# A change to a kernel

A Trainium2 kernel in Tile. Each change is traced through the code before it is run; then its result is given, and at the end why.

## The inputs

From the reference program:

~~~python
D_MODEL = 1024
BATCH = 1
SEQ = 128
DEPTH = 2
DEC_BATCH = 1
DEC_SEQ = 512
PAST_LEN = 256
GRID_W = 64
HEAD_DIM = 64
N_HEADS = D_MODEL // HEAD_DIM
KV_HEADS = N_HEADS // 4
ATT_WIDTH = N_HEADS * HEAD_DIM
KV_WIDTH = KV_HEADS * HEAD_DIM
ROPE_FREQS = HEAD_DIM // 4
ROPE_THETA = 10000.0
Q_BLOCK = 128
GLA_HEADS = 4
GLA_DK = D_MODEL // 2 // GLA_HEADS
GLA_DV = D_MODEL // GLA_HEADS
GLA_QK_WIDTH = GLA_HEADS * GLA_DK
GLA_V_WIDTH = GLA_HEADS * GLA_DV
GATE_RANK = 16
GATE_NORM = 16.0
GLA_CHUNK = 64
N_KEYS = 128
N_EXPERTS = N_KEYS * N_KEYS
PEER_HEADS = 8
PEER_TOPK = 16
PEER_QDIM = 256
PEER_HALF = PEER_QDIM // 2
PEER_BLOCK = 128
ALPHA = (2.0 * DEPTH) ** 0.25
BETA = (8.0 * DEPTH) ** -0.25
LN_EPS = 1e-5
RMS_EPS = 1e-6
IN_SIZES = (ATT_WIDTH, KV_WIDTH, KV_WIDTH, GLA_QK_WIDTH, GLA_QK_WIDTH, GLA_V_WIDTH, GLA_V_WIDTH, 2 * GATE_RANK, 2 * D_MODEL)
IN_SPLITS = tuple(int(s) for s in np.cumsum(IN_SIZES)[:-1])
IN_WIDTH = int(sum(IN_SIZES))
~~~

The reference program's inputs, by name, type and shape:

~~~text
x_prompt: float32 [1, 128, 1024]
x_sample: float32 [1, 512, 1024]
cache_k: float32 [1, 2, 256, 4, 64]
cache_v: float32 [1, 2, 256, 4, 64]
state_gla: float32 [1, 2, 2, 4, 128, 256]
c: float32 [1, 1024]
c_ctx: float32 [1024]
ada_w: float32 [2, 1024, 6144]
ada_b: float32 [2, 6144]
w_in: float32 [2, 1024, 6688]
q_norm: float32 [2, 64]
k_norm: float32 [2, 64]
gate_w2: float32 [2, 2, 16, 512]
gate_b: float32 [2, 2, 512]
gla_norm: float32 [2, 256]
w_attn_o: float32 [2, 1024, 1024]
w_gla_o: float32 [2, 1024, 1024]
w_out: float32 [2, 1024, 1024]
ln1_g: float32 [2, 1024]
ln1_b: float32 [2, 1024]
ln2_g: float32 [2, 1024]
ln2_b: float32 [2, 1024]
peer_wq: float32 [2, 1024, 2048]
peer_sub_keys: float32 [2, 2, 128, 128]
peer_u: float32 [2, 16384, 1024]
peer_v: float32 [2, 16384, 1024]
~~~

## The kernel

This version passes the check below. Parts that the changes do not touch are left out, as marked.

~~~python
from contextlib import ExitStack, nullcontext
import concourse.bass as bass
import concourse.tile as tile
from concourse import mybir
from concourse._compat import with_exitstack
F32 = mybir.dt.float32
I32 = mybir.dt.int32
U32 = mybir.dt.uint32
BF16 = mybir.dt.bfloat16
AF = mybir.ActivationFunctionType
OP = mybir.AluOpType
AX = mybir.AxisListType
PSUM = bass.MemoryType.PSUM
DRAM = bass.MemoryType.DRAM
F32R = mybir.dt.float32r
L = 2
D = 1024
ND = D // 128
SP, SS, PAST = 128, 512, 256
H, G, HD = 16, 4, 64
GH, DK, DV = 4, 128, 256
CH = 64
NK = 128
PH, TOPK = 8, 16
NSLOT = PH * TOPK
ALPHA = (2.0 * L) ** 0.25
LN_EPS = 1e-5
RMS_EPS = 1e-6
CW = 256
# ... lines 30 to 53 stand in the diff
LN1G, LN1B, LN2G, LN2B = range(4)
W_K, W_V, W_Q, W_GMA, W_GQK, W_GV, W_GO, W_GMG = 0, 1, 2, 6, 10, 14, 18, 22
@with_exitstack
def kernel_body(ctx: ExitStack, tc, xp, xs, ck, cv, st, cond, adaw, adab, win, wglr,
                              nrm, w2, gb, gn, wao, wgo, wout, lnp, wq, sk, pu, put, pv, rope, cst, msk,
                              yp, ys, nk_out, nv_out, ns_out):
    nc = tc.nc
    def sided(tr):
        side = ("right", "left")[tr]
        return lambda name: tc.tile_pool(name=name + str(tr), bufs=1, side=side, reuse_waits="tile")
    def opener(stack, tr):
        mk = sided(tr)
        return lambda name: stack.enter_context(mk(name))
    pool = lambda name, **k: ctx.enter_context(tc.tile_pool(name=name, bufs=1, **k))
    consts = pool("consts")
    lay = pool("lay")
    sm = pool("sm")
    dram = pool("dram", space=DRAM)
    ps = pool("ps", space=PSUM)
# ... lines 73 to 81 stand in the diff
    nc.vector.tensor_copy(keys, wide)
    def psb(name):
        return ps.tile([128, 1024], F32, tag="big", bufs=2, name=name)
    def psm(name, tr=0):
        return ps.tile([128, 512], F32, tag=f"mm{tr}", bufs=2, name=name)
    cnt = [0]
    def evac(out, in_, scale=None):
        cnt[0] += 1
        if cnt[0] % 2:
            if scale is None:
                nc.scalar.activation(out, in_, AF.Copy)
            else:
                nc.scalar.activation(out, in_, AF.Copy, scale=scale)
        elif scale is None:
            nc.vector.tensor_copy(out, in_)
        else:
            nc.vector.tensor_scalar(out, in_, scale, None, op0=OP.mult)
# ... lines 99 to 103 left out
    nc.scalar.activation(csil, condt, AF.Tanh, scale=0.5)
# ... lines 105 to 107 left out
    class Weights:
        def __init__(self, pool_, split, bufs):
            self.pool, self.split, self.bufs = pool_, split, bufs
        def __call__(self, src):
            raw, h, lo = [], [], []
            for i in range(2):
                r = self.pool.tile([128, 4, CW], F32, tag="w", bufs=self.bufs, name="w")
                nc.sync.dma_start(r, src[:, 4 * i:4 * i + 4, :])
                raw.append(r)
                if not self.split:
                    continue
                wh = self.pool.tile([128, 4, CW], F32R, tag="wh", bufs=3, name="wh")
                nc.scalar.activation(wh, r, AF.Copy)
                wl = self.pool.tile([128, 4, CW], F32R, tag="wl", bufs=3, name="wl")
                (nc.vector, nc.gpsimd)[i].tensor_sub(wl, r, f32(wh))
                h.append(wh)
                lo.append(wl)
            if not self.split:
                return [lambda j: raw[j // 4][:, j % 4, :]]
            return [lambda j: h[j // 4][:, j % 4, :], lambda j: lo[j // 4][:, j % 4, :]]
# ... lines 128 to 131 left out
    def accumulate(out, mk):
        n = len(mk)
        for i, (lt, rt) in enumerate(mk):
            nc.tensor.matmul(out, lt, rt, start=(i == 0), stop=(i == n - 1))
    def ada(l, vs, W):
        p = lp[l]
        for v in vs:
            mp = psm("modp")
            m3 = mp[:, 0:2 * ND].rearrange("p (c s) -> p c s", s=2)
            def turn(t, mr):
                for k in range(2):
                    nc.tensor.transpose(m3[:, 2 * t + k, :], mr[:, k * 128:(k + 1) * 128], ident[0:2, 0:2])
            late = None
            for t in range(4):
                w = W(adaw[l, 4 * v + t])
                rp = psm("modr")
                accumulate(rp[0:2, 0:CW], [(csil[:, j, :], w[0](j)) for j in range(ND)])
                mr = lay.tile([2, CW], F32, tag="mr", bufs=2, name="mr")
                nc.vector.tensor_copy(mr, rp[0:2, 0:CW])
                if late:
                    turn(*late)
                late = t, mr
                yield 3.5
            turn(*late)
            mod = lay.tile([128, ND, 2], F32, tag=f"mod{v}", bufs=2, name="mod")
            nc.vector.tensor_add(mod, m3, p["adb"][:, ND * v:ND * v + ND, None].to_broadcast([128, ND, 2]))
            if v in (SCALE1, SCALE2):
                nc.vector.tensor_scalar(mod, mod, 1.0, None, op0=OP.add)
            elif v == GATE1:
                nc.vector.tensor_scalar(mod, mod, 0.5, None, op0=OP.mult)
            p["mod", v] = mod
            if v in (SHIFT1, SCALE1):
                continue
            rp = psm("rowp")
            nc.tensor.transpose(rp[0:2 * ND, 0:128], mod.rearrange("p c s -> p (c s)"), ident)
            rows = lay.tile([2 * ND, 128], F32, tag="rows", bufs=2, name="rows")
            nc.vector.tensor_copy(rows, rp[0:2 * ND, 0:128])
            rowd = dram.tile([2 * ND, 128], F32, name=f"rowd{l}{v}")
            nc.sync.dma_start(rowd, rows)
            p["row", v] = rowd
        yield 0.5
# ... lines 173 to 195 left out
        nc.sync.dma_start(t, bass.AP(tensor=lnp.tensor, offset=lnp.offset + (l * 4 + k) * D, ap=[[0, 128], [1, D]]))
# ... lines 197 to 202 left out
        nc.vector.tensor_scalar(yi, x.bitcast(I32), 1, None, op0=OP.arith_shift_right)
        nc.vector.tensor_scalar(yi, yi, -1.0, float(0x5F3759DF), op0=OP.mult, op1=OP.add)
        nc.vector.tensor_scalar(x, x, -0.5, None, op0=OP.mult)
        for _ in range(3):
# ... lines 207 to 213 left out
    last_gather = {}
    x_dram, x1_dram, h2_dram, tops = {}, {}, {}, {}
# ... lines 216 to 219 left out
    def mixer(tr, l, W):
        nb = (1, 4)[tr]
        T = nb * 128
# ... lines 223 to 226 left out
        nkc = (1, 6)[tr]
        KEYS = nkc * 128
        split = W.split
        XD = F32R if split else F32
        def xtiles(pl, name):
            if not split:
                return [pl.tile([128, ND, T], F32, name=name)]
            return [pl.tile([128, ND, T], F32R, name=name + "h"), pl.tile([128, ND, T], F32R, name=name + "l")]
# ... lines 235 to 272 left out
        x1_dram[tr, l], h2_dram[tr, l] = x1d, h2d
        ys_ = ExitStack()
        if tr == 0:
            yT = xtiles(opener(ys_, 0)("yT"), "yT")
        hs = ExitStack()
        hp = opener(hs, tr)("hT")
        hT = xtiles(hp, "hT")
        jg = off // 64
        with mkp("ld") as ld:
            for b in range(nb):
                x = ld.tile([128, D], F32, tag="x", bufs=1 + tr, name="x")
                nc.sync.dma_start(x, x_rows(tr, l, b))
                v = ld.tile([128, ND, 128], F32, tag="v", bufs=2, name="v") if split else hT[0]
                for j0 in range(0, ND, jg):
                    xt = ptile("xt")
# ... lines 288 to 296 stand in the diff
        with mkp("gla") as gl:
            reset = gl.tile([128, T], F32, name="reset")
            nc.sync.dma_start(reset, cst[:, 128:128 + T])
            masks = gl.tile([128, 2, 128], U32, name="masks")
            nc.sync.dma_start(masks, msk)
            amat = []
            for d in range(2):
                amat.append(gl.tile([128, nb, 128], F32, name=f"amat{d}"))
# ... lines 305 to 307 left out
            if split:
                wg = gl.tile([128, ND, 32], F32R, name="wgh")
                wgl = gl.tile([128, ND, 32], F32R, name="wgl")
# ... lines 311 to 379 left out
            def scan(h):
# ... lines 381 to 385 left out
                for d in range(2):
                    t = psm("A", tr)
                    for b in range(nb):
                        sl = slice(b * 128, (b + 1) * 128)
# ... lines 390 to 404 left out
                for n_ in range(ncb):
                    last = n_ == ncb - 1
                    for d in range(2):
                        cc = (n_, ncb - 1 - n_)[d]
                        b, hf = divmod(cc, 2)
# ... lines 410 to 437 left out
                for b in range(nb):
                    sl = sg[:, b * DV:(b + 1) * DV]
# ... lines 440 to 455 left out
        with mkp("att") as at:
# ... lines 457 to 466 left out
                sq = at.tile([128, nb * CW], F32, tag="pr", bufs=2, name="sq")
# ... lines 468 to 475 left out
            def place(n, q, b, kd):
                src = n[:, b * 4:(b + 1) * 4, :]
                out = kd[:, :, 0, :]
                if tr == 0:
                    nc.vector.tensor_mul(out, src, p["nrm"][:, None, 2 * q, :].to_broadcast([128, 4, HD]))
                else:
# ... lines 482 to 484 left out
                    r4 = rt[:, 2 * q + 1, b].rearrange("p (a s f) -> p a s f", a=2, s=2)
                    for s in range(2):
                        nc.vector.tensor_mul(t5[:, :, :, s, :], s5[:, :, :, 1 - s, :],
                                             r4[:, None, :, s, :].to_broadcast([128, 4, 2, 16]))
                    nc.vector.tensor_mul(src, src, rt[:, None, 2 * q, b, :].to_broadcast([128, 4, HD]))
# ... lines 490 to 496 stand in the diff
            def put_k(kd, kc):
                t3 = transposed(kd).rearrange("p (g k) -> p g k", g=G)
                dst = kT[:, :, kc * 128:(kc + 1) * 128]
                if not split:
                    evac(dst, t3)
                    return
                nc.scalar.activation(dst, t3, AF.Copy)
                nc.vector.tensor_sub(dst[64:128], t3[64:128], f32(dst[64:128]))
            def new_kd():
                return at.tile([128, G, 2, HD], F32, tag="kd", bufs=2, name="kd")
            n = head_norm(proj(W(win[l, W_K]), hT), 1.0 / HD, RMS_EPS)
# ... lines 508 to 529 left out
            def prep(g, b):
# ... lines 531 to 535 left out
                t3 = transposed(qd).rearrange("p (k t) -> p k t", k=4)
# ... lines 537 to 539 left out
                if split:
                    q.append(at.tile([128, 4, 128], F32R, tag="ql", bufs=2, name="ql"))
# ... lines 542 to 544 left out
            def heads(g, b):
                q = qn[g, b]
                po = psm("po", tr)
                rs = sm.tile([128, 4], F32, tag="rs", bufs=3, name="rs")
                for hh in range(4):
                    s = ptile("s")
                    for k0 in range(0, KEYS, 512):
                        k1 = min(KEYS, k0 + 512)
                        if split:
                            accumulate(s[:, k0:k1], [(q_[:, hh, :], kT[:, g, k0:k1]) for q_ in q])
                        else:
                            accumulate(s[:, k0:k1], [(q[0][0:64, hh, :], kT[0:64, g, k0:k1])])
                    nm = sm.tile([128, 1], F32, tag="nm", bufs=4, name="nm")
# ... lines 558 to 567 stand in the diff
                nc.vector.reciprocal(rs, rs)
# ... lines 569 to 575 stand in the diff
                ae = at.tile([128, 2, 128], F32, tag="ao", bufs=2, name="ae")
                evac(ae, t[:, 0:256].rearrange("p (k t) -> p k t", k=2))
                nc.sync.dma_start(aod[2 * g:2 * g + 2, :, b * 128:(b + 1) * 128].rearrange("k p t -> p k t"), ae)
            gbs = [(g, b) for g in range(G) for b in range(nb)]
            yield from prep(*gbs[0])
            for i, gb_ in enumerate(gbs):
                if i + 1 < len(gbs):
                    yield from prep(*gbs[i + 1])
                yield from heads(*gb_)
        def gated(name, wg_, wo_, srcd, first, yT=None):
            with mkp(name) as mx:
                src = load_xT(mx, "gx", srcd)
                for i in range(4):
                    ts = [ptile("gt") for _ in range(2)]
                    w = W(win[l, wg_ + i])
# ... lines 591 to 620 left out
        with mkp("out") as op:
# ... lines 622 to 626 left out
            def spare(name):
                if tr == 0:
                    return W.pool.tile([128, D], F32, tag="w", bufs=W.bufs, name=name)
                return op.tile([128, D], F32, tag="h2", bufs=2, name=name)
# ... lines 631 to 644 left out
            with mkp("yo") as yo:
                gate = load_mod(yo.tile([128, D], F32, name="gate"), l, GATE1, c)
                for i in range(4):
                    sl = slice(i * CW, (i + 1) * CW)
# ... lines 649 to 658 left out
            hp = opener(hs, tr)("h2T")
            h2T = xtiles(hp, "h2T")
            with mkp("ln") as ln:
# ... lines 662 to 670 left out
                for b in range(nb):
                    rb, xb = r[:, b, :], x[:, b, :]
                    nc.scalar.activation(rb, rb, AF.Identity, scale=rstd[:, b:b + 1], bias=nmu[:, b:b + 1])
                    h2 = spare("h2")
# ... lines 675 to 680 left out
                    for j0 in range(0, ND, jg):
# ... lines 682 to 685 left out
                        t3 = t.rearrange("p (j t) -> p j t", j=jg)
# ... lines 687 to 704 left out
            hs.close()
        if tr == 0:
            ys_.close()
    def top16(v, i, src, n):
        nc.vector.max(v[:, 0:8], src)
        nc.vector.max_index(i[:, 0:8], v[:, 0:8], src)
        wk = sm.tile([128, NK], F32, tag="wk", bufs=2, name="wk")
        nc.vector.match_replace(wk[:, 0:n], v[:, 0:8], src, -3.0e38)
        nc.vector.max(v[:, 8:16], wk[:, 0:n])
        nc.vector.max_index(i[:, 8:16], v[:, 8:16], wk[:, 0:n])
    def front(tr, l, b, res, own, groups):
        idx = own.tile([128, NSLOT], I32, tag=f"idx{tr}", bufs=1 + 3 * tr, name="idx")
# ... lines 717 to 726 stand in the diff
            ti = own.tile([128, HG, 2, TOPK], U32, tag=f"ti{tr}", bufs=2, name="ti")
            for h in range(n):
                hh = h0 + h
                assert lp[l]["qp", tr] > hh
                qT = sm.tile([128, 2, 128], F32, tag="qT", bufs=2, name="qT")
                nc.sync.dma_start(qT, tops[tr, l][2 * hh:2 * hh + 2, :, b * 128:(b + 1) * 128]
                                  .rearrange("k p t -> p k t"))
                s = psm("sc", tr)
                for k in range(2):
                    nc.tensor.matmul(s[:, k * NK:(k + 1) * NK], qT[:, k, :], lp[l]["sk"][:, k, :], start=True, stop=True)
                for k in range(2):
                    top16(tv[:, h, k, :], ti[:, h, k, :], s[:, k * NK:(k + 1) * NK], NK)
# ... lines 739 to 759 left out
            sv = sm.tile([128, HG, TOPK], F32, tag="sv", name="sv")
# ... lines 761 to 767 left out
            for h in range(n):
                oh = sm.tile([128, TOPK, NC], F32, tag="oh", name="oh")
                nc.vector.tensor_tensor(oh, iota[:, None, :].to_broadcast([128, TOPK, NC]),
                                        sf[:, h, :, None].to_broadcast([128, TOPK, NC]), OP.is_equal)
                nc.vector.tensor_mul(oh, oh, cidx[:, None, h, :].to_broadcast([128, TOPK, NC]))
                nc.vector.tensor_reduce(xf[:, h], oh, axis=AX.X, op=OP.add)
                yield 2.7
# ... lines 775 to 783 stand in the diff
            gs = sm.tile([128, HG], F32, tag="gs", name="gs")[:, 0:n]
            nc.vector.tensor_reduce(gs, g, axis=AX.X, op=OP.add)
            nc.vector.reciprocal(gs, gs)
            nc.vector.tensor_scalar(gs, gs, 0.5, None, op0=OP.mult)
            nc.vector.tensor_mul(g, g, gs[:, :, None].to_broadcast([128, n, TOPK]))
            h0 += n
            res[b, 0] = h0 * TOPK
            yield 1
    class Peer:
        def __init__(self, tr, l, pl, bufs):
            self.tr, self.l, self.pl, self.bufs = tr, l, pl, bufs
            self.own = pl if tr else sm
            self.fin = None
# ... lines 797 to 803 stand in the diff
        def tile(self):
            return self.pl.tile([128, D], F32, tag="gat", bufs=self.bufs, name="gat")
        def gather(self, src, b, k):
            assert k < self.res[b, 0]
            t = self.tile()
            after = last_gather.get(self.l - 1) if self.tr == 0 else None
            with tc.issue_after(after) if after is not None else nullcontext():
                i = nc.gpsimd.indirect_dma_start(
                    out=t, out_offset=None, in_=src,
                    in_offset=bass.IndirectOffsetOnAxis(ap=self.res[b][0][:, k:k + 1], axis=0))
            if self.tr == 1:
                last_gather[self.l] = i.ins
            return t
# ... lines 817 to 873 stand in the diff
            dots, g = self.dots[b][:, k0:k1], self.res[b][1][:, k0:k1]
            t_ = self.own.tile([128, k1 - k0], F32, tag=f"tt{tr}{k1 - k0}", name="tt")
            nc.vector.tensor_mul(t_, dots, dots)
            nc.vector.tensor_scalar(t_, t_, 0.044715, 1.0, op0=OP.mult, op1=OP.add)
            nc.vector.tensor_mul(t_, t_, dots)
            nc.scalar.activation(t_, t_, AF.Tanh, scale=0.7978845608028654)
            nc.vector.tensor_mul(dots, dots, g)
            nc.vector.scalar_tensor_tensor(dots, t_, 1.0, dots, op0=OP.add, op1=OP.mult)
# ... lines 882 to 899 stand in the diff
                    used[side] = True
                elif side == 1:
                    nc.scalar.activation(v, v, AF.Copy, scale=w_)
                    nc.gpsimd.tensor_add(acc, acc, v)
                else:
                    nc.vector.scalar_tensor_tensor(acc, v, w_, acc, op0=OP.mult, op1=OP.add)
                yield 1.5
            acc = accs[0]
            if used[1]:
                nc.vector.tensor_add(acc, acc, accs[1])
            yield from self.finish(b, acc, acc, x)
        def load_fin(self, tile_):
            l, c = self.l, self.c
            return load_mod(tile_("fg"), l, GATE2, c), load_ln(tile_("fw"), l, LN2G), load_ln(tile_("fb"), l, LN2B)
        def load_x1(self, x, b):
            nc.sync.dma_start(x, x1_dram[self.tr, self.l][b * 128:(b + 1) * 128, :])
            return x
        def finish(self, b, total, acc, x):
            tr, l = self.tr, self.l
            gate, lg, lb = self.fin if self.fin else self.load_fin(lambda name: self.tile())
            nc.vector.tensor_mul(acc, total, gate)
            nc.vector.scalar_tensor_tensor(acc, x, ALPHA, acc, op0=OP.mult, op1=OP.add)
            stt = sm.tile([128, 2, 6], F32, tag="bn", bufs=2, name="bn")
            for i in range(2):
                nc.vector.bn_stats(stt[:, i, :], acc[:, i * 512:(i + 1) * 512])
            mv = sm.tile([128, 2], F32, tag="mv", bufs=2, name="mv")
            nc.vector.bn_aggr(mv, stt.rearrange("p a b -> p (a b)"))
            nc.vector.tensor_scalar(mv[:, 1:2], mv[:, 1:2], LN_EPS, None, op0=OP.add)
            rstd = rsqrt(mv[:, 1:2])
            nc.vector.scalar_tensor_tensor(mv[:, 0:1], mv[:, 0:1], -1.0, rstd, op0=OP.mult, op1=OP.mult)
            nc.scalar.activation(acc, acc, AF.Identity, scale=rstd, bias=mv[:, 0:1])
            nc.vector.tensor_mul(acc, acc, lg)
            nc.vector.tensor_add(acc, acc, lb)
            if l == L - 1:
                dst = (yp, ys)[tr]
            else:
                if tr not in x_dram:
                    x_dram[tr] = dram.tile([self.nb * 128, D], F32, name=f"xd{tr}")
# ... lines 938 to 954 stand in the diff
                    if q == 0:
                        nc.vector.tensor_scalar(ki, self.res[b][0], 7, NK - 1, op0=OP.arith_shift_right, op1=OP.bitwise_and)
                    else:
                        nc.vector.tensor_scalar(ki, self.res[b][0], NK - 1, None, op0=OP.bitwise_and)
# ... lines 959 to 1030 stand in the diff
            e = min(live, key=lambda v: v[0])
            g, total, a, b = e[1][0]
            try:
                v = next(g)
                e[0] += v * (b - a) / total
                yield v
            except StopIteration:
                e[1].pop(0)
                if e[1]:
                    e[0] = max(e[0], e[1][0][2])
                else:
                    live.remove(e)
    def ahead(g, offset):
        while True:
            with tc.high_priority(offset):
# ... lines 1046 to 1051 left out
        for _ in range(n):
            yield next(g)
    parts = {}
    def s_mixer(l):
        st_ = ExitStack()
        m = mixer(1, l, Weights(opener(st_, 1)("wp"), True, 3))
        parts[l] = st_, m
# ... lines 1059 to 1062 left out
    def s_peer(l):
        ms, m = parts[l]
        with ExitStack() as st_:
            assert parts["p_peer", l] == "done"
            parts["p_close", l].close()
            p = Peer(1, l, opener(st_, 0)("sgat"), GB)
            f0, u0 = p.front(0, (2, 2, 2, 2)), p.u_rows(0)
            yield from weave([(m, 88.0, 0.0, 1.0)],
                             [(take(f0, 7), 12.0, 0.28, 0.38), (take(u0, U0), 1.5 * U0, 0.4, 1.0)],
                             [(take(f0, 7), 12.0, 0.52, 0.64), (take(f0, 7), 12.0, 0.77, 0.89)])
# ... lines 1073 to 1100 stand in the diff
            yield from mixer(0, l, Weights(opener(st_, 0)("wp"), False, 4))
    def p_peer(l):
        st_ = parts["p_close", l] = ExitStack()
        if True:
            p = Peer(0, l, opener(st_, 0)("gat"), PB)
            tracks = [[(p.front(0), 50.0, 0.0, 0.12), (p.u_rows(0), 192.0, 0.12, 0.55), (p.v_rows(0), 197.0, 0.55, 1.0)]]
            if l + 1 < L:
                tracks.append([(p_ada(l + 1), 90.0, 0.05, 0.95)])
            yield from weave(*tracks)
        parts["p_peer", l] = "done"
    def wait(key):
        while key not in parts:
            yield 1.0
    def merge(*tracks):
        for _ in weave(*tracks):
# ... lines 1116 to 1126 left out
def _layout(i):
# ... lines 1128 to 1143 left out
    sp = np.cumsum([0, 1024, 256, 256, 512, 512, 1024, 1024, 32, 2048])
    q, k, v, gq, gk, gv, go, gl, gm = [w[:, :, sp[n]:sp[n + 1]] for n in range(9)]
    gqk = np.concatenate([gq.reshape(L, D, GH, DK), gk.reshape(L, D, GH, DK)], axis=-1).reshape(L, D, 2 * GH * DK)
    o["win"] = wtiles(np.concatenate([k, v, q, gm[:, :, :D], gqk, gv, go, gm[:, :, D:]], axis=-1))
    o["wglr"] = np.ascontiguousarray(gl.reshape(L, ND, 128, 32).transpose(0, 2, 1, 3))
    def swap(n):
        return n.reshape(L, 2, 2, 16)[:, :, ::-1, :].reshape(L, HD)
    o["nrm"] = np.ascontiguousarray(np.stack([a["q_norm"], swap(a["q_norm"]), a["k_norm"], swap(a["k_norm"])], axis=1))
    o["w2"] = a["gate_w2"]
    o["gb"] = np.ascontiguousarray(a["gate_b"].reshape(L, 2, GH, DK).transpose(0, 3, 1, 2))
    o["gn"] = cols(a["gla_norm"])
    o["wao"], o["wgo"], o["wout"], o["wq"] = (wtiles(a[n]) for n in ("w_attn_o", "w_gla_o", "w_out", "peer_wq"))
# ... lines 1156 to 1162 stand in the diff
    ang = np.stack([(pos // 64).astype(f32)[:, None] * inv, (pos % 64).astype(f32)[:, None] * inv], axis=1)
    cs, sn = np.cos(ang).astype(f32), np.sin(ang).astype(f32)
    tab = np.stack([np.stack([cs, cs], axis=2).reshape(SS, HD), np.stack([-sn, sn], axis=2).reshape(SS, HD)])
# ... lines 1166 to 1173 stand in the diff
                                             axis=1).astype(np.uint32))
    return {n: np.ascontiguousarray(o[n]) for n in _INS}
def _build(arrays):
    import numpy as np
    import concourse.bacc as bacc
    nc = bacc.Bacc("TRN2", target_bir_lowering=False, num_devices=1)
    args = [nc.dram_tensor(f"in_{n}", arrays[n].shape, mybir.dt.from_np(arrays[n].dtype), kind="ExternalInput").ap()
            for n in _INS]
    args += [nc.dram_tensor(f"out_{i}", s, F32, kind="ExternalOutput").ap() for i, s in enumerate(_OUTS)]
# ... lines 1183 to 1185 left out
def kernel(**inputs):
    from concourse.bass_utils import run_bass_kernel_spmd
# ... lines 1188 to 1193 left out
~~~

## The check

Each version is built for the chip and then run in the instruction-level simulator with its race detector on. The run must end, and the outputs must be finite and agree with the reference within bounds. A version can fail by a data race, a semaphore race, a deadlock, NaN or inf, wrong values, a read of memory that it has not written, or a refusal by the build. The simulator fills memory that was never written with NaN and refuses most reads of bytes that still belong to an earlier tile. Tile gives a tile its slot at its first write; tiles of one tag take their slots in the order in which the code first writes them, while other ready work may be reordered; a deadlock over slots is found when the kernel is built.

## Change 1, to the kernel above

~~~diff
--- before.py
+++ after.py
@@ -30,24 +30,21 @@
 UC = 256
 SB = 4
 PB = 6
-UB = 5
-UN = 2
-UM = 1
-VN = 2
-VM = 1
+UB = 6
 HG = 4
+HELP = (((2, 2), (2, 2)), ((2, 4), (4, 4)))
+RF = (0.02, 0.2, 0.46, 0.74, 1.0)
+FF = (0.06, 0.12, 0.3, 0.45)
+DF = (0.0, 1.0)
 DENSE = (2, 3)
-VDENSE = (0, 1)
+ROWS = (0, 1)
 CIS = (16, 32)
+HI = 16
+QBS = (2, 4)
 TG = 16
-VB = 4
-GB = 8
-SN = 4
-VP = 4
+GB = 6
 U0 = 56
 YB = 3
-SM = 1
-PITCH = NK * NK + 64
 PAIRS = [(i, j) for i in range(TOPK) for j in range(TOPK) if (i + 1) * (j + 1) <= TOPK]
 NC = len(PAIRS)
 SHIFT1, SCALE1, GATE1, SHIFT2, SCALE2, GATE2 = range(6)
@@ -73,9 +70,7 @@
     ident = consts.tile([128, 128], F32, name="ident")
     iota = consts.tile([128, NC], F32, name="iota")
     nc.sync.dma_start(ident, cst[:, 0:128])
-    tpos = consts.tile([128, 1], F32, name="tpos")
     nc.sync.dma_start(iota, cst[:, 128 + SS:128 + SS + NC])
-    nc.sync.dma_start(tpos, cst[:, 256 + SS:256 + SS + 1])
     keys = consts.tile([128, NK], BF16, name="keys")
     wide = sm.tile([128, NK], F32, tag="wk", bufs=2, name="wide")
     nc.sync.dma_start(wide, cst[:, 128 + SS:256 + SS])
@@ -288,9 +283,12 @@
                     for j in range(jg):
                         nc.tensor.transpose(xt[:, j * 128:(j + 1) * 128], x[:, (j0 + j) * 128:(j0 + j + 1) * 128], ident)
                     for j in range(jg):
-                        nc.scalar.activation(v[:, j0 + j, :], xt[:, j * 128:(j + 1) * 128], AF.Identity,
-                                             scale=p["mod", SCALE1][:, j0 + j, c:c + 1],
-                                             bias=p["mod", SHIFT1][:, j0 + j, c:c + 1])
+                        xj = xt[:, j * 128:(j + 1) * 128]
+                        m1, m0 = (p["mod", k][:, j0 + j, c:c + 1] for k in (SCALE1, SHIFT1))
+                        if j % 2:
+                            nc.vector.tensor_scalar(v[:, j0 + j, :], xj, m1, m0, op0=OP.mult, op1=OP.add)
+                        else:
+                            nc.scalar.activation(v[:, j0 + j, :], xj, AF.Identity, scale=m1, bias=m0)
                 if split:
                     put_split([h[:, :, b * 128:(b + 1) * 128] for h in hT], v)
                 yield 4
@@ -490,7 +488,7 @@
                     nc.vector.tensor_add(out, src, tb)
                 nc.scalar.activation(kd[:, :, 1, :], out, AF.Copy)
             def transposed(kd):
-                t = psm("kTp", tr)
+                t = psm("kTp", tr * (1 - l))
                 for g in range(G):
                     nc.tensor.transpose(t[:, g * 128:(g + 1) * 128], kd[:, g].rearrange("p a d -> p (a d)"), ident)
                 return t
@@ -558,10 +556,14 @@
                     nc.vector.tensor_reduce(nm, s[:, 0:KEYS], axis=AX.X, op=OP.max, negate=True)
                     pr = at.tile([128, KEYS], F32, tag="pr", bufs=2, name="pr")
                     nc.scalar.activation(pr, s[:, 0:KEYS], AF.Exp, bias=nm, accum_out=rs[:, hh:hh + 1])
-                    for kc in range(nkc):
-                        nc.tensor.transpose(s[:, kc * 128:(kc + 1) * 128], pr[:, kc * 128:(kc + 1) * 128], ident)
                     pT = at.tile([128, KEYS], F32, tag="pT", bufs=2, name="pT")
-                    nc.scalar.activation(pT, s[:, 0:KEYS], AF.Copy)
+                    for c0 in range(0, nkc, 4):
+                        c1 = min(nkc, c0 + 4)
+                        t = psm("pTp", tr) if tr and l else s
+                        for kc in range(c0, c1):
+                            nc.tensor.transpose(t[:, (kc - c0) * 128:(kc - c0 + 1) * 128],
+                                                pr[:, kc * 128:(kc + 1) * 128], ident)
+                        nc.scalar.activation(pT[:, c0 * 128:c1 * 128], t[:, 0:(c1 - c0) * 128], AF.Copy)
                     accumulate(po[:, hh * HD:(hh + 1) * HD],
                                [(pT[:, kc * 128:(kc + 1) * 128], V[:, kc, g * HD:(g + 1) * HD]) for kc in range(nkc)])
                     yield 2.8
@@ -569,7 +571,7 @@
                 ao = at.tile([128, 4, HD], F32, tag="ao", bufs=2, name="ao")
                 nc.vector.tensor_mul(ao, po[:, 0:CW].rearrange("p (h d) -> p h d", d=HD),
                                      rs[:, :, None].to_broadcast([128, 4, HD]))
-                t = psm("aoT", tr)
+                t = psm("aoT", tr * (1 - l))
                 for k in range(2):
                     nc.tensor.transpose(t[:, k * 128:(k + 1) * 128],
                                         ao[:, 2 * k:2 * k + 2, :].rearrange("p h d -> p (h d)"), ident)
@@ -717,10 +719,6 @@
         g_ = own.tile([128, PH, TOPK], F32, tag=f"g{tr}", bufs=1 + 3 * tr, name="g")
         res[b] = [idx, g_.rearrange("p h k -> p (h k)")]
         res[b, 0] = 0
-        dense = tr == 1 and b in DENSE
-        if dense:
-            ei = own.tile([128, NSLOT], I32, tag="eidx", bufs=2, name="eidx")
-            res[b].append(ei)
         h0 = 0
         for n in groups:
             tv = own.tile([128, HG, 2, TOPK], F32, tag=f"tv{tr}", bufs=2, name="tv")
@@ -775,9 +773,6 @@
             sl = slice(h0 * TOPK, (h0 + n) * TOPK)
             xe = xf[:, 0:n].rearrange("p h k -> p (h k)")
             nc.vector.tensor_copy(idx[:, sl], xe)
-            if dense:
-                nc.vector.tensor_scalar(xe, xe, tpos, float(-l * NK * NK), op0=OP.add, op1=OP.add)
-                nc.vector.tensor_copy(ei[:, sl], xe)
             g = g_[:, h0:h0 + n, :]
             nc.vector.tensor_sub(g, sv[:, 0:n], sv[:, 0:n, 0:1].to_broadcast([128, n, TOPK]))
             nc.scalar.activation(g, g, AF.Exp)
@@ -797,7 +792,6 @@
             self.up = pl
             self.nb = (1, 4)[tr]
             self.c = 1 - tr
-            self.two = 2 if tr else 1
             self.res, self.dots, self.h, self.ready = {}, {}, {}, {}
         def front(self, b, groups=(HG,) * (PH // HG)):
             yield from front(self.tr, self.l, b, self.res, self.own, groups)
@@ -817,57 +811,22 @@
         def new_dots(self, b):
             self.dots[b] = self.own.tile([128, NSLOT], F32, tag=f"dots{self.tr}", bufs=1 + 3 * self.tr, name="dots")
             return self.dots[b]
+        def helped(self, k, uv, b):
+            n = HELP[self.tr][uv][b != ROWS[0]]
+            return n > 0 and k % n == 0
         def u_rows(self, b):
-            h2 = self.up.tile([128, D], F32, tag=("acc0", "h2")[self.tr], bufs=1, name="h2")
+            h2 = self.pl.tile([128, D], F32, tag=("acc0", "h2")[self.tr], bufs=1, name="h2")
             nc.sync.dma_start(h2, h2_dram[self.tr, self.l][b * 128:(b + 1) * 128, :])
             dots = self.new_dots(b)
             for k in range(NSLOT):
                 u = self.gather(pu, b, k)
-                if self.tr == 0 and k % UN < UM:
+                if self.helped(k, 0, b):
                     nc.gpsimd.tensor_mul(u, u, h2)
                     nc.scalar.activation(u, u, AF.Copy, accum_out=dots[:, k:k + 1])
                 else:
                     nc.vector.scalar_tensor_tensor(u, u, 1.0, h2, op0=OP.mult, op1=OP.mult, accum_out=dots[:, k:k + 1])
                 self.ready[b] = k + 1
                 yield 1.5
-        def dense(self, dp, blocks):
-            n = len(blocks)
-            h2T = dp.tile([128, ND, n * 128], F32, name="h2Td")
-            for i, b in enumerate(blocks):
-                x = dp.tile([128, D], F32, tag="ho", bufs=2, name="x")
-                nc.sync.dma_start(x, h2_dram[self.tr, self.l][b * 128:(b + 1) * 128, :])
-                t = psb("h2td")
-                for j in range(ND):
-                    nc.tensor.transpose(t[:, j * 128:(j + 1) * 128], x[:, j * 128:(j + 1) * 128], ident)
-                evac(h2T[:, :, i * 128:(i + 1) * 128], t.rearrange("p (j t) -> p j t", j=ND))
-                self.h[b] = dram.tile([128, PITCH], F32, name=f"hd{self.l}{b}")
-                nc.sync.dma_start(self.h[b][:, NK * NK:PITCH], ident[:, 0:PITCH - NK * NK])
-                yield 4
-            for e in range(NK * NK // 512):
-                t = psb("hp")
-                for e2 in range(2):
-                    uc = dp.tile([128, ND, UC], F32, tag="uc", bufs=UB, name="uc")
-                    nc.sync.dma_start(uc, put[self.l, 2 * e + e2])
-                    for i in range(n):
-                        accumulate(t[:, i * 512 + e2 * UC:i * 512 + (e2 + 1) * UC],
-                                   [(h2T[:, j, i * 128:(i + 1) * 128], uc[:, j, :]) for j in range(ND)])
-                    yield 6.8
-                ho = dp.tile([128, 1024], F32, tag="ho", bufs=2, name="ho")
-                nc.scalar.activation(ho, t, AF.Copy)
-                for i, b in enumerate(blocks):
-                    nc.sync.dma_start(self.h[b][:, e * 512:(e + 1) * 512], ho[:, i * 512:(i + 1) * 512])
-        def u_elems(self, b, part, parts):
-            if part == 0:
-                self.new_dots(b)
-            dots = self.dots[b]
-            a = self.h[b][:, :]
-            flat = bass.AP(tensor=a.tensor, offset=a.offset, ap=[[1, 128 * PITCH], [1, 1]])
-            for k in range(part * NSLOT // parts, (part + 1) * NSLOT // parts):
-                with tc.issue_after(last_gather[self.l]):
-                    nc.gpsimd.indirect_dma_start(out=dots[:, k:k + 1], out_offset=None, in_=flat,
-                                                 in_offset=bass.IndirectOffsetOnAxis(ap=self.res[b][2][:, k:k + 1], axis=0))
-                self.ready[b] = k + 1
-                yield 1.05
         def weigh(self, b, k0, k1):
             tr = self.tr
             assert self.ready[b] >= k1
@@ -882,18 +841,16 @@
         def v_rows(self, b):
             tr, pl = self.tr, self.pl
             dots = self.dots[b]
-            accs = [self.up.tile([128, D], F32, tag=f"acc{i}", bufs=(self.two, 1)[i], name="acc")
-                    for i in range(2 if tr == 0 or b == 3 else 1)]
+            accs = [self.up.tile([128, D], F32, tag=f"acc{i}", bufs=1, name="acc") for i in range(2)]
             used = [False, False]
-            step = NSLOT // VP if tr else NSLOT
             for k in range(NSLOT):
-                if k % step == 0:
-                    self.weigh(b, k, k + step)
+                if k == 0:
+                    self.weigh(b, 0, NSLOT)
                 if k == NSLOT - 4:
                     x = self.load_x1(self.tile(), b)
                 v = self.gather(pv, b, k)
                 w_ = dots[:, k:k + 1]
-                side = int(b == 3 and k % SN < SM) if tr else int(k % VN < VM)
+                side = int(self.helped(k, 1, b))
                 acc = accs[side]
                 if not used[side]:
                     nc.scalar.activation(acc, v, AF.Copy, scale=w_)
@@ -938,17 +895,48 @@
                 dst = x_dram[tr]
             nc.sync.dma_start(dst[b * 128:(b + 1) * 128, :], acc)
             yield 5
-        def v_dense(self, vp, blocks):
+        def dense(self, dp, blocks):
             n = len(blocks)
             T = n * 128
-            CI = CIS[self.l]
-            i1 = vp.tile([128, T, 2], BF16, name="i1")
-            i2 = vp.tile([128, T, 2], BF16, name="i2")
-            wp_ = vp.tile([128, T, 3, 2], BF16, name="wparts")
-            wt = vp.tile([128, T], F32, name="wt")
+            CI, QB = CIS[self.l], QBS[self.l]
+            per = CI // HI
+            h2T = dp.tile([128, ND, T], F32, name="h2Td")
             for i, b in enumerate(blocks):
+                x = dp.tile([128, D], F32, tag="uv", bufs=UB, name="x")
+                nc.sync.dma_start(x, h2_dram[self.tr, self.l][b * 128:(b + 1) * 128, :])
+                t = psb("h2td")
+                for j in range(ND):
+                    nc.tensor.transpose(t[:, j * 128:(j + 1) * 128], x[:, j * 128:(j + 1) * 128], ident)
+                evac(h2T[:, :, i * 128:(i + 1) * 128], t.rearrange("p (j t) -> p j t", j=ND))
+                yield 4
+            Q = {}
+            def acts(hf):
+                q = dp.tile([128, HI, T], F32, tag="Q", bufs=QB, name="Q")
+                for i in range(0, HI, 2):
+                    t = psm("hp", 1)
+                    for e in range(2):
+                        uc = dp.tile([128, ND, NK], F32, tag="uv", bufs=UB, name="uc")
+                        nc.sync.dma_start(uc, put[self.l, hf * HI + i + e])
+                        accumulate(t[:, e * T:(e + 1) * T], [(uc[:, j, :], h2T[:, j, :]) for j in range(ND)])
+                        yield 3.42
+                    y = dp.tile([128, 2 * T], F32, tag="y", bufs=2, name="y")
+                    nc.scalar.activation(y, t, AF.Square, scale=0.044715 ** 0.5)
+                    nc.vector.scalar_tensor_tensor(y, y, 1.0, t, op0=OP.add, op1=OP.mult)
+                    nc.scalar.activation(y, y, AF.Tanh, scale=0.7978845608028654)
+                    nc.vector.scalar_tensor_tensor(q[:, i:i + 2, :].rearrange("p i t -> p (i t)"), y, 1.0, t,
+                                                   op0=OP.add, op1=OP.mult)
+                Q[hf] = q
+            done = 0
+            while done < QB:
+                yield from acts(done)
+                done += 1
+            i1 = dp.tile([128, T, 2], BF16, name="i1")
+            i2 = dp.tile([128, T, 2], BF16, name="i2")
+            gp = dp.tile([128, T, 3, 2], BF16, name="gparts")
+            gt = dp.tile([128, T], F32, name="gt")
+            for i, b in enumerate(blocks):
+                assert self.res[b, 0] == NSLOT
                 sl = slice(i * 128, (i + 1) * 128)
-                self.weigh(b, 0, NSLOT)
                 t = psm("kT", 1)
                 for q in range(2):
                     ki = self.own.tile([128, NSLOT], I32, tag="ki", name="ki")
@@ -959,72 +947,72 @@
                     kf = self.own.tile([128, NSLOT], F32, tag="kf", bufs=2, name="kf")
                     nc.vector.tensor_copy(kf, ki)
                     nc.tensor.transpose(t[:, q * 128:(q + 1) * 128], kf, ident)
-                nc.tensor.transpose(t[:, 256:384], self.dots[b], ident)
+                nc.tensor.transpose(t[:, 256:384], self.res[b][1], ident)
                 nc.scalar.activation(i1[:, sl], t[:, 0:128, None].to_broadcast([128, 128, 2]), AF.Copy)
                 nc.scalar.activation(i2[:, sl], t[:, 128:256, None].to_broadcast([128, 128, 2]), AF.Copy)
-                nc.vector.tensor_copy(wt[:, sl], t[:, 256:384])
+                nc.vector.tensor_copy(gt[:, sl], t[:, 256:384])
                 yield 1
             for q in range(3):
-                nc.vector.tensor_copy(wp_[:, :, q], wt[:, :, None].to_broadcast([128, T, 2]))
+                nc.vector.tensor_copy(gp[:, :, q], gt[:, :, None].to_broadcast([128, T, 2]))
                 if q < 2:
-                    nc.vector.tensor_sub(wt, wt, wp_[:, :, q, 0])
+                    nc.vector.tensor_sub(gt, gt, gp[:, :, q, 0])
             pairs = keys.rearrange("p (i w) -> p i w", w=2)
-            def build(c):
-                w = vp.tile([128, CI, T], F32, tag="W", bufs=2, name="W")
+            def spread(c):
                 for t0 in range(0, T, TG):
                     sl = slice(t0, t0 + TG)
-                    a = vp.tile([128, TG, NK], BF16, tag="A", bufs=2, name="A")
+                    a = dp.tile([128, TG, NK], BF16, tag="A", bufs=2, name="A")
                     nc.vector.tensor_tensor(a.rearrange("p t (i w) -> p t i w", w=2),
                                             pairs[:, None].to_broadcast([128, TG, NK // 2, 2]),
                                             i1[:, sl, None, :].to_broadcast([128, TG, NK // 2, 2]), OP.is_equal)
-                    eq = vp.tile([128, TG, CI], BF16, tag="eq", bufs=2, name="eq")
+                    eq = dp.tile([128, TG, CI], BF16, tag="eq", bufs=2, name="eq")
                     eq2 = eq.rearrange("p t (i w) -> p t i w", w=2)
                     nc.vector.tensor_tensor(eq2, pairs[:, None, c * CI // 2:(c + 1) * CI // 2].to_broadcast([128, TG, CI // 2, 2]),
                                             i2[:, sl, None, :].to_broadcast([128, TG, CI // 2, 2]), OP.is_equal)
-                    bw = vp.tile([128, TG, 3, CI], BF16, tag="bw", bufs=2, name="bw")
+                    bw = dp.tile([128, TG, 3, CI], BF16, tag="bw", bufs=2, name="bw")
                     nc.vector.tensor_tensor(bw.rearrange("p t q (i w) -> p (t q) i w", w=2),
                                             eq[:, :, None, :].to_broadcast([128, TG, 3, CI]),
-                                            wp_[:, sl].rearrange("p t q w -> p (t q) w")[:, :, None, :]
+                                            gp[:, sl].rearrange("p t q w -> p (t q) w")[:, :, None, :]
                                             .to_broadcast([128, TG * 3, CI // 2, 2]), OP.mult)
-                    t = psm("Wp", 1)
+                    t = psm("Gp", 1)
                     for j in range(TG):
                         for q in range(3):
                             nc.tensor.matmul(t[:, j * CI:(j + 1) * CI], a[:, j, :], bw[:, j, q, :],
                                              start=(q == 0), stop=(q == 2))
-                    nc.scalar.activation(w[:, :, sl].rearrange("p i t -> p t i"),
-                                         t[:, 0:TG * CI].rearrange("p (t i) -> p t i", i=CI), AF.Copy)
-                    yield
-                self.W[c] = w
-            accs = None
-            self.W = {}
-            for _ in build(0):
-                yield 1.3
+                    t3 = t[:, 0:TG * CI].rearrange("p (t i) -> p t i", i=CI)
+                    for k in range(per):
+                        w = Q[c * per + k][:, :, sl].rearrange("p i t -> p t i")
+                        nc.vector.tensor_tensor(w, w, t3[:, :, k * HI:(k + 1) * HI], OP.mult)
+                    yield 0.027 * 3 * TG
+            accs = [psb("vacc") for _ in blocks]
+            yield from spread(0)
             nch = NK // CI
             for c in range(nch):
-                nxt = build(c + 1) if c + 1 < nch else iter(())
-                if accs is None:
-                    accs = [psb("vacc") for _ in blocks]
-                w = self.W.pop(c)
-                if c + 1 == nch:
-                    rest = vp.tile([128, CI, T], F32, tag="W", bufs=2, name="rest").rearrange("p i t -> p (i t)")
-                    xs_ = [self.load_x1(rest[:, i * D:(i + 1) * D], b) for i, b in enumerate(blocks)]
-                for j in range(CI):
-                    key = c * CI + j
-                    v = vp.tile([128, D], F32, tag="v", bufs=VB, name="v")
-                    nc.sync.dma_start(v, bass.AP(tensor=pv.tensor, offset=pv.offset + (self.l * NK * NK + key) * D,
-                                                 ap=[[NK * D, 128], [1, D]]))
-                    for i in range(n):
-                        for s in range(2):
-                            nc.tensor.matmul(accs[i][:, s * 512:(s + 1) * 512], w[:, j, i * 128:(i + 1) * 128],
-                                             v[:, s * 512:(s + 1) * 512],
-                                             start=(key == 0), stop=(key == NK - 1))
-                    next(nxt, None)
-                    yield 4.7
-                for _ in nxt:
-                    yield 1.3
+                nxt = spread(c + 1) if c + 1 < nch else iter(())
+                for hf in range(c * per, (c + 1) * per):
+                    w = Q[hf]
+                    for j in range(HI):
+                        key = hf * HI + j
+                        v = dp.tile([128, D], F32, tag="uv", bufs=UB, name="v")
+                        nc.sync.dma_start(v, bass.AP(tensor=pv.tensor, offset=pv.offset + (self.l * NK * NK + key) * D,
+                                                     ap=[[NK * D, 128], [1, D]]))
+                        for i in range(n):
+                            for s in range(2):
+                                nc.tensor.matmul(accs[i][:, s * 512:(s + 1) * 512], w[:, j, i * 128:(i + 1) * 128],
+                                                 v[:, s * 512:(s + 1) * 512],
+                                                 start=(key == 0), stop=(key == NK - 1))
+                        yield 3.44
+                        if done >= min(nch, c + 2) * per:
+                            yield next(nxt, 0.0)
+                    del Q[hf]
+                    if done < NK // HI:
+                        yield from acts(done)
+                        done += 1
+                yield from nxt
+            rest = dp.tile([128, HI, T], F32, tag="Q", bufs=QB, name="rest").rearrange("p i t -> p (i t)")
+            xs_ = [self.load_x1(rest[:, i * D:(i + 1) * D], b) for i, b in enumerate(blocks)]
+            self.fin = self.load_fin(lambda name: self.tile())
             for i, b in enumerate(blocks):
-                acc = self.up.tile([128, D], F32, tag="acc0", bufs=self.two, name="acc")
-                yield from self.finish(b, accs[i], acc, xs_[i])
+                yield from self.finish(b, accs[i], rest[:, (n + i) * D:(n + i + 1) * D], xs_[i])
     def weave(*tracks):
         live = [[t[0][2], list(t)] for t in tracks]
         while live:
@@ -1073,28 +1061,22 @@
             ms.close()
             parts["s_peer", l] = "open"
             ds = ExitStack()
-            dn = p.dense(opener(ds, 1)("dense"), DENSE)
-            def elems(b, p0, p1):
-                for i in range(p0, p1):
-                    yield from p.u_elems(b, i, VP)
-            yield from weave([(f0, 12.0, 0.0, 0.02), (u0, 192.0 - 1.5 * U0, 0.02, 0.65), (p.u_rows(1), 192.0, 0.65, 1.0)],
-                             [(dn, 450.0, 0.0, 0.65), (elems(2, 0, 1), 34.0, 0.7, 1.0)],
-                             [(p.front(1), 50.0, 0.1, 0.3), (p.front(2), 50.0, 0.3, 0.5), (p.front(3), 50.0, 0.7, 1.0)])
+            p.up = opener(ds, 1)("dense")
+            r, f = RF, FF
+            r0, r1 = ROWS
+            d0, d1 = DENSE
+            yield from weave([(p.dense(p.up, DENSE), 1010.0, DF[0], DF[1])],
+                             [(u0, 192.0 - 1.5 * U0, r[0], r[1]), (p.v_rows(r0), 197.0, r[1], r[2]),
+                              (p.u_rows(r1), 192.0, r[2], r[3]), (p.v_rows(r1), 197.0, r[3], r[4])],
+                             [(f0, 12.0, 0.0, 0.01), (p.front(d0), 50.0, 0.01, f[0]), (p.front(d1), 50.0, f[0], f[1]),
+                              (p.front(r1), 50.0, f[2], f[3])])
             ds.close()
-            vs = ExitStack()
-            p.up = opener(vs, 1)("vd")
-            p.fin = p.load_fin(lambda name: p.up.tile([128, D], F32, name=name))
-            vd = p.v_dense(p.up, VDENSE)
-            yield from weave([(vd, 630.0, 0.0, 1.0)],
-                             [(elems(2, 1, VP), 100.0, 0.0, 0.25), (elems(3, 0, VP), 135.0, 0.25, 0.6)],
-                             [(p.v_rows(2), 197.0, 0.01, 0.5), (p.v_rows(3), 197.0, 0.5, 1.0)])
-            vs.close()
         parts["s_done", l] = True
     def p_ada(l):
         with ExitStack() as st_:
             layer_params(l)
             vs = (SHIFT1, SCALE1) if l == 0 else (SHIFT1, SCALE1, GATE1, SCALE2, SHIFT2, GATE2)
-            yield from ada(l, vs, Weights(opener(st_, 0)("wa"), False, 4 - 2 * l))
+            yield from ada(l, vs, Weights(opener(st_, 0)("wa"), False, (8, 2)[l]))
     def p_mixer(l):
         assert l == 0 or parts["s_peer", l - 1] == "open"
         with ExitStack() as st_:
@@ -1156,7 +1138,7 @@
     o["lnp"] = np.ascontiguousarray(np.stack([a["ln1_g"], a["ln1_b"], a["ln2_g"], a["ln2_b"]], axis=1)).reshape(L, 32, 128)
     o["sk"] = np.ascontiguousarray(a["peer_sub_keys"].transpose(0, 3, 1, 2))
     o["pu"], o["pv"] = a["peer_u"].reshape(L * NK * NK, D), a["peer_v"].reshape(L * NK * NK, D)
-    o["put"] = a["peer_u"].reshape(L, NK * NK // UC, UC, ND, 128).transpose(0, 1, 4, 3, 2)
+    o["put"] = a["peer_u"].reshape(L, NK, NK, ND, 128).transpose(0, 2, 4, 3, 1)
     f32 = np.float32
     pos = np.arange(SS)
     inv = (f32(10000.0) ** (-np.arange(16, dtype=f32) / f32(16))).astype(f32)
@@ -1166,8 +1148,7 @@
     o["rope"] = np.ascontiguousarray(tab.reshape(2, 4, 128, HD).transpose(2, 0, 1, 3))
     rs = np.broadcast_to((pos % CH != 0).astype(f32), (128, SS))
     it = np.broadcast_to(np.arange(NK, dtype=f32), (128, NK))
-    tp = (np.arange(128) * PITCH).astype(f32)[:, None]
-    o["cst"] = np.ascontiguousarray(np.concatenate([np.eye(128, dtype=f32), rs, it, tp], axis=1))
+    o["cst"] = np.ascontiguousarray(np.concatenate([np.eye(128, dtype=f32), rs, it], axis=1))
     j = np.arange(128)
     same = (j[:, None] // CH) == (j[None, :] // CH)
     o["msk"] = np.ascontiguousarray(np.stack([same & (j[:, None] <= j[None, :]), same & (j[:, None] >= j[None, :])],
~~~

### Trace

1. Hunks in order.
- Constants: `UB` 6, `GB` 8 to 6; new `HELP`, `RF`, `FF`, `DF`, `ROWS`, `HI`, `QBS`; `DENSE` kept; `PITCH` and others removed.
- `tpos` and its `cst` column removed.
- Mixer load: odd `j` evacuates on VectorE.
- `transposed` and `aoT`: tag `mm{tr*(1-l)}`.
- `heads`: probabilities transposed in chunks of four, through `pTp` when `tr and l`.
- `front`: `eidx` removed.
- `Peer`: `helped`; `h2` from `self.pl`; two accumulators in `v_rows`; one `weigh`.
- `dense` replaces the old `dense`, `u_elems` and `v_dense`: tags `uv`, `Q`, `y`, `A`, `eq`, `bw`; PSUM `h2td`, `hp`, `kT`, `Gp`, `vacc`.
- `s_peer`: one weave. `p_ada`: 8 weight buffers at l=0. Host: `put` and `cst` layouts.

2. Constants and `cst`. The remaining printed `cst` reads end at 256+SS = 768; the new width is 128+512+128 = 768. No printed line names a removed constant.

3. Mixer load. `tensor_scalar(v, xj, m1, m0, mult, add)` has one PSUM tensor input and two [128,1] F32 scalars of one dtype, which the Trainium skill's VectorE page requires. The result is x*m1+m0, as the activation gives. ScalarE and VectorE reading one `xt` bank are serialized by Tile's bank tracking.

4. `heads`, tr=1, l=0: `t = s`. Chunk 0 overwrites s[:,0:512] after `pr` has been read from s; ScalarE copies 512 columns; chunk 4..6 rewrites s[:,0:256], a WAR that Tile orders; pT[:,512:768] is copied. All 768 columns are written. For tr=0, nkc=1 and one chunk results.

5. At l=1 `pTp` and `po` share mm1, two slots. First writes: pTp0 takes A, pTp1 takes B, `po` takes A after pTp0's copy, and later `pTp` tiles rotate through B. The next head needs only B. `po` is freed by the `ao` multiply; `aoT` is in mm0. Could mm0 starve? `kTp` and `aoT` are each evacuated at once, and `modp` keeps only one mm0 slot while `modr` rotates through the other. No closed chain among the printed mm0 users.

6. `helped`. tr=0: n=2, so even k, as `k % 2 < 1` before. tr=1 gives `HELP[1][0]` = (2,4) and `HELP[1][1]` = (4,4). In `v_rows` k=0 is side 1 and writes accs[1] by `activation`; k=1 writes accs[0]. Both are initialised before adding, and merged. GpSimd operands are SBUF tiles.

7. `weigh(b, 0, 128)` asserts `ready >= 128`: `u_rows(r)` precedes `v_rows(r)` in one track. `v_rows` is lazy and reads `self.up` after `p.up` becomes the dense pool, which closes after the weave. Accumulators have one buffer, and the two `v_rows` run in sequence.

8. Host `put`: [L,i1,i2,j,p] transposed (0,2,4,3,1) gives [L,i2,p,j,i1]. `put[l, key]` is [128,8,128]. Output t[:, e*T:(e+1)*T] is [i1, 256 tokens], two halves of one 2 KiB bank. The second `start` clears bits of a finished group only, which loses no data by the Trainium skill's PSUM page.

9. Gelu: Square(t*sqrt(.044715)) = .044715t²; (y+1)*t; Tanh; (y+1)*t. Multiplying by g, which holds the 0.5, equals `weigh`. Each VectorE op has one PSUM input. `Gp` yields [i1, (t,i2)] with the three-part gate; `w` is Q's view as p t i, shape [128,16,16], like the t3 slice. The v rows at offset key, stride NK*D, are expert i1*128+key, agreeing.

10. Loop at l=0: CI=16, per=1, QB=2, nch=8. Before c=0, done=2. c=0 runs `spread(1)` on Q[1]; after 16 keys Q[0] is dropped, `acts(2)` reuses its slot, done=3. c=3: done=5, as min(8,5) requires. c=6: done=8, and `spread(7)` has Q[7]. c=7: `nxt` is empty. Each spread has 256/16 = 16 steps.

11. Loop at l=1: CI=32, per=2, QB=4, nch=4. done=4; spread(1) uses Q[2],Q[3]; hf 0 and 1 refill to done=6; c=1 reads Q[4],Q[5]; c=2 has done=8 and reads Q[6],Q[7]; c=3 finishes. No Q is used after `del`, and no slot request precedes the code that frees its holder.

12. Schedule assertion: `assert self.res[b, 0] == NSLOT` needs front(2) and front(3) complete. At l=0, dense spends 2*4 + 2*16*3.42 = 117.4 of 1010, position 0.1163; after the first block's yield it is 0.1173. front(3) runs in 0.06..0.12 with total 50. It passes only if the yields before its last segment sum below about (0.1173-0.06)/0.0012 = 47.7. Visible yields per group of four are 10.8+1; the rest are in lines left out. The `take(f0, 7)` pieces, nominally 12 per group of two, suggest under 24 per group of four, but this is not proven. At l=1 the position is 0.225, with ample slack. This remains a narrow residual.

13. Other order: front(1) is planned for 0.3 to 0.45 and u_rows(1) begins at 0.46. `idx1` and `g1` have 4 buffers.

14. PSUM holds. `accs` takes both `big` slots; nothing dense emits afterwards asks for `big`. `hp`, `kT`, `Gp` and `sc` share mm1, each freed by operations coded before the next request of its chain. Whether tr=0 `ptile` asks for `big` is left out.

15. `gat` has 6 slots: `fin` holds 3, `x` one, leaving two for gathers. If `v_rows` finishes earlier, it takes x plus 3, emitted without a yield and then released. No hold chain exceeds six.

16. Tail: `rest` is 16*256 = 4*D elements; columns 0,1 hold x1 and 2,3 the result. x is loaded by DMA and acc is written by `tensor_mul` before being read. `total` is the only PSUM input there.

17. Space at l=1 in the dense pool: uv 24, Q 64, h2Td 8, y 4, i1/i2/gp/gt 6, A 8, eq 2, bw 6, accumulators 8 = 130 KiB. The old `vd` pool had W 64, small 6, A 8, eq/bw 8, v 16, accumulators 12, fin 12 = 126 KiB. `GB` frees 8 KiB and `eidx` 1 KiB, so the peak does not grow. At l=0: 94 against 90, likewise offset. `wa` grows by 16 KiB at the start; its neighbours are left out.

18. Weighing. Layout, arithmetic, Q rotation and PSUM holds close. The riskiest new access is the in-place `nc.vector.tensor_tensor(w, w, ...)` on Q blocks, closed by `if done >= min(nch, c + 2) * per`. Residuals are the narrow front(3) assertion and the early `wa` space, both build refusals if they fail. A pass is forecast.

Verdict before the run: it passes the check (chance of passing: 77 in 100).

### Result

The version passed the check.

## Why change 1 passed

A near version deadlocked:

~~~text
DeadlockException: Deadlock detected!
Tile h2_20365 (needed by I-20366, InstDMACopy from kernel.py::820) is waiting for a slot of tag 'h2' (without tag= or offset=, a tile's tag is its name) of pool 'sgat0' (bufs=1); all of that tag's slots are held by h2_11774.
Tile sv_12752 (needed by I-12756, InstMax from kernel.py::715) is waiting for a slot of tag 'sv' (without tag= or offset=, a tile's tag is its name) of pool 'sm' (bufs=1); all of that tag's slots are held by sv_12723.
[cut]
~~~

From that version to this one (the hunks that bear on the fault; 7 others are left out):

~~~diff
--- before.py
+++ after.py
@@ -1064,8 +1063,12 @@
             ds = ExitStack()
             p.up = opener(ds, 1)("dense")
-            yield from weave([(p.dense(p.up, DENSE), 1010.0, 0.0, 1.0)],
-                             [(f0, 12.0, 0.0, 0.02), (u0, 192.0 - 1.5 * U0, 0.02, 0.2), (p.v_rows(0), 197.0, 0.2, 0.46),
-                              (p.u_rows(1), 192.0, 0.46, 0.74), (p.v_rows(1), 197.0, 0.74, 1.0)],
-                             [(p.front(2), 50.0, 0.0, 0.04), (p.front(3), 50.0, 0.04, 0.08), (p.front(1), 50.0, 0.3, 0.45)])
+            r, f = RF, FF
+            r0, r1 = ROWS
+            d0, d1 = DENSE
+            yield from weave([(p.dense(p.up, DENSE), 1010.0, DF[0], DF[1])],
+                             [(u0, 192.0 - 1.5 * U0, r[0], r[1]), (p.v_rows(r0), 197.0, r[1], r[2]),
+                              (p.u_rows(r1), 192.0, r[2], r[3]), (p.v_rows(r1), 197.0, r[3], r[4])],
+                             [(f0, 12.0, 0.0, 0.01), (p.front(d0), 50.0, 0.01, f[0]), (p.front(d1), 50.0, f[0], f[1]),
+                              (p.front(r1), 50.0, f[2], f[3])])
             ds.close()
         parts["s_done", l] = True
~~~

The fragile place is the set of `front` generators sharing one-slot scratch. `sm` has `bufs=1`, so `sm.tile([128, HG, TOPK], F32, tag="sv", name="sv")` has one slot. `front` holds it across `yield 2.7`, then reads `sv[:, 0:n, 0:1]`. If a second `front` writes its own `sv` between those points, the new tile waits for a reader coded after it. Tile may reorder ready work, so that wait becomes a deadlock if the reader in turn needs a tile of another shared tag, such as `wk`, whose first write is queued behind the second `front`'s; the cut message does not show which.

The line that prevents this is `(f0, 12.0, 0.0, 0.01), (p.front(d0), 50.0, 0.01, f[0])`: all the sequence's remaining fronts sit in one track, and `weave` starts the next only after `StopIteration`. The `front` in `p_peer` writes the same `sv` tag; whether it can overlap these is decided in lines left out.

The near version put `(f0, 12.0, 0.0, 0.02)` in the row track and `(p.front(2), 50.0, 0.0, 0.04)` in another, both starting at 0.0. Its message fits: `sv_12752` is held by `sv_12723`, likely those two fronts. `h2_20365` waiting on `h2_11774` is likely a consequence: block 0's rows need `f0`'s indices, so block 1's `h2` never gets its slot. The rule comes from the code and the slot message. The kernel before the change also had two tracks, but `f0` ended near 0.02 and `p.front(1)` began at 0.1. Tile finds this while building, so nothing reaches a chip.

The trace in hindsight. Right outcome, but no step decided the real risk: step 13 looked at the fronts' planned times and four-slot `idx1` and `g1`, not at single-slot `sv`, and step 18 ranked the Q update as riskiest.

Step 15 is false in "it takes x plus 3, emitted without a yield": `x` is taken at k = 124, so four `yield 1.5` pass before `finish` takes its three tiles.

The counts in steps 10, 11, 16 and 17 recompute correctly (130 against 126 KiB; `wa` 16 KiB more). Step 12's assertion margin, step 14's `ptile` and step 17's `wa` space rested on left-out lines; the pass settles that each held in this build.

To carry over. When a change moves generators between interleaved tracks, list the single-slot tags each holds across a `yield`, and check that two users of such a tag stay in one track or cannot overlap.
